# A change to a kernel

A Trainium2 kernel in raw Bass. Each change is traced through the code before it is run; then its result is given, and at the end why.

## The inputs

From the reference program:

~~~python
D_MODEL = 1024
BATCH = 1
SEQ = 1024
DEPTH = 1
DEC_BATCH = 8
DEC_SEQ = 4
PAST_LEN = 8192
PAGE_SIZE = 128
SSM_D_INNER = 1536
SSM_HEAD_DIM = 64
SSM_HEADS = SSM_D_INNER // SSM_HEAD_DIM
SSM_GROUPS = 4
SSM_HEADS_PER_GROUP = SSM_HEADS // SSM_GROUPS
SSM_STATE = 128
SSM_CONV = 4
SSM_CHUNK = 128
SSM_CONV_DIM = SSM_D_INNER + 2 * SSM_GROUPS * SSM_STATE
GM_WIDTH = 512
GM_GROUPS = 4
GM_GROUP_DIM = GM_WIDTH // GM_GROUPS
GM_CHUNK = 128
IN_DIM = SSM_D_INNER + SSM_CONV_DIM + SSM_HEADS + 2 * GM_WIDTH
MEM_LEN = 256
MEM_HEADS = 4
MEM_HEAD_DIM = D_MODEL // MEM_HEADS
MOE_GROUPS = 4
MOE_EXPERTS_PER_GROUP = 4
MOE_EXPERTS = MOE_GROUPS * MOE_EXPERTS_PER_GROUP
MOE_TOP_K = 2
MOE_D_FF = 512
MOE_BLOCK = 128
NORM_EPS = 1e-6
kernel_name = 'hybrid_ssd_gmlp_hmoe_decode_step'
~~~

The reference program's inputs, by name, type and shape:

~~~text
x_prompt: float32 [1, 1024, 1024]
x_sample: float32 [8, 4, 1024]
mem_prompt: float32 [1, 256, 1024]
state_ssm: float32 [1, 8, 24, 64, 128]
state_conv: float32 [1, 8, 3, 2560]
cache_mem_k: float32 [1, 8, 256, 4, 256]
cache_mem_v: float32 [1, 8, 256, 4, 256]
norm_mix: float32 [1, 1024]
w_in: float32 [1, 1024, 5144]
conv_w: float32 [1, 4, 2560]
conv_b: float32 [1, 2560]
dt_bias: float32 [1, 24]
a_log: float32 [1, 24]
d_skip: float32 [1, 24]
ssm_norm: float32 [1, 1536]
w_a_proj: float32 [1, 1536, 1024]
gm_ln_g: float32 [1, 512]
gm_ln_b: float32 [1, 512]
gm_ws: float32 [1, 4, 128, 128]
gm_bs: float32 [1, 4, 128]
w_b_proj: float32 [1, 512, 1024]
w_gate: float32 [1, 1024, 2048]
b_gate: float32 [1, 2048]
w_out: float32 [1, 1024, 1024]
norm_mem: float32 [1, 1024]
norm_memkv: float32 [1, 1024]
w_mem_q: float32 [1, 1024, 1024]
w_mem_k: float32 [1, 1024, 1024]
w_mem_v: float32 [1, 1024, 1024]
w_mem_o: float32 [1, 1024, 1024]
norm_ffn: float32 [1, 1024]
w_router_group: float32 [1, 1024, 4]
b_router_group: float32 [1, 4]
w_router_expert: float32 [1, 1024, 16]
b_router_expert: float32 [1, 4, 4]
w_expert_gate: float32 [1, 16, 1024, 512]
w_expert_up: float32 [1, 16, 1024, 512]
w_expert_down: float32 [1, 16, 512, 1024]
norm_final: float32 [1024]
~~~

## The kernel

This version passes the check below. Parts that the changes do not touch are left out, as marked.

~~~python
from contextlib import ExitStack
import numpy as np
import concourse.bass as bass
import concourse.mybir as mybir
from concourse.alu_op_type import AluOpType as ALU
ACT = mybir.ActivationFunctionType
AX = mybir.AxisListType.X
F32 = mybir.dt.float32
I32 = mybir.dt.int32
U32 = mybir.dt.uint32
F32R = mybir.dt.float32r
P = 128
# ... lines 13 to 15 left out
NB, LS = 8, 4
NS = NB * LS
T = SEQ + NS
# ... lines 19 to 22 left out
H, HD, G, R, N = 24, 64, 4, 6, 128
DI = H * HD
GW = R * HD
CONV = 4
CD = DI + 2 * G * N
CF = CD // P
XF = DI // P
GM = 512
GMF = GM // P
ML, MH, MD = 256, 4, 256
# ... lines 33 to 47 left out
    def __init__(self, eng, sem, base=0):
        self.eng, self.sem, self.base, self.n = eng, sem, base, 0
# ... lines 50 to 53 left out
def mid(ap, n):
    return ap.unsqueeze(1).to_broadcast([ap.shape[0], n, ap.shape[1]])
def last(ap, n):
    return ap.unsqueeze(2).to_broadcast([ap.shape[0], ap.shape[1], n])
# ... lines 58 to 75 left out
    def sem(self, name):
        s = self.nc.alloc_semaphore(name)
        self.sems.append(s)
        return s
# ... lines 80 to 86 left out
def stage_constants(g):
    nc, d = g.nc, g.d
    ps = g.psum
    with ExitStack() as ctx:
# ... lines 91 to 119 left out
        def _(pool):
# ... lines 121 to 124 left out
            nc.gpsimd.memset(g.rowmask[:], 1.0).then_inc(s_one, 1)
# ... lines 126 to 133 left out
            sel(g.colmask[:], g.colmask[:], [[-LS, NB], [1, NS]], ALU.is_ge, 0.0, 0, 0).then_inc(s_msk, 1)
            sel(g.rowmask[:], g.rowmask[:], [[-LS, NB]], ALU.is_ge, 0.0, 0, 1).then_inc(s_msk, 1)
# ... lines 136 to 142 left out
        def _(pe):
# ... lines 144 to 146 left out
            nc.tensor.transpose(ps[:, 1, 0:VEC_B], vb[:], g.ident[0:VEC_B, 0:VEC_B]).then_inc(s_tr, 1)
            for f in range(CF):
                tr = nc.tensor.transpose(ps[:, 2, f * 3 * NB:(f + 1) * 3 * NB], sc[:, f * P:(f + 1) * P],
                                         g.ident[0:3 * NB, 0:3 * NB])
            tr.then_inc(s_tr2, 1)
# ... lines 152 to 156 left out
        def _(dve):
# ... lines 158 to 163 left out
            nc.vector.tensor_copy(g.cst[:].rearrange("p f r -> p (f r)"), ps[:, 2, 0:CF * 3 * NB]).then_inc(s_ev, 1)
def stage_norm(g, tag, x, gain, dst, tiles, x_dram=None, rows_dram=None):
    nc, ps = g.nc, g.psum
    RING = 3
    assert tiles % RING == 0 or tiles < RING
    ring = min(RING, tiles)
    with ExitStack() as ctx:
# ... lines 171 to 203 left out
        def _(pool):
# ... lines 205 to 207 left out
            nc.gpsimd.tensor_scalar(ms[:], ss[:], 1.0 / D, EPS, ALU.mult, ALU.add).then_inc(s_ms, 1)
# ... lines 209 to 217 left out
        def _(act):
# ... lines 219 to 226 left out
            for t in range(tiles):
# ... lines 228 to 232 left out
                nc.scalar.activation(xn[:, q, :], x[:, t, :], ACT.Copy, scale=rstd[:, t:t + 1]).then_inc(s_xn, 1)
        @block.tensor
        def _(pe):
            for t in range(tiles):
# ... lines 237 to 240 left out
                for k in range(DK):
                    tr = nc.tensor.transpose(ps[:, 2 * q + k // 4, (k % 4) * P:(k % 4 + 1) * P],
                                             xn[:, q, k * P:(k + 1) * P], g.ident[:])
                tr.then_inc(s_tr, 1)
# ... lines 245 to 267 left out
def stage_rows(g):
    nc, ps, hT = g.nc, g.psum, g.R2T
# ... lines 270 to 272 left out
    with ExitStack() as ctx:
# ... lines 274 to 327 left out
        def _(pe):
            for j in range(NZ + 1):
                for c in range(NT):
# ... lines 331 to 343 left out
                    if n == NT:
                        pe.wait_ge(s_dte, 2)
                        for t in range(NT):
                            tr = nc.tensor.transpose(ps[:, 6, t * H:(t + 1) * H], dtT[:, t * P:(t + 1) * P],
                                                     g.ident[0:H, 0:H])
                        tr.then_inc(s_dt, 1)
# ... lines 350 to 366 left out
        def _(act):
            def softplus():
# ... lines 369 to 371 left out
                nc.scalar.activation(t1[:], t1[:], ACT.Exp, scale=-1.0).then_inc(s_act, 1)
# ... lines 373 to 380 left out
            def w_high(j):
                act.wait_ge(s_w[j % 2], 16 * (j // 2 + 1))
                for p in range(PW):
# ... lines 384 to 387 left out
                    nc.scalar.activation(piece(wh, p), raw(j, p), ACT.Copy).then_inc(s_wh, 1)
            def high(c):
                nc.scalar.activation(tile(hh, c), tile(hT, c), ACT.Copy).then_inc(s_hh, 1)
# ... lines 391 to 394 left out
            nc.scalar.activation(wdth[:], wdt[:], ACT.Copy).then_inc(s_dh, 1)
# ... lines 396 to 419 left out
        def _(dve):
# ... lines 421 to 424 left out
            def low(c):
                dve.wait_ge(s_hh, c + 1)
                nc.vector.tensor_tensor(tile(hl, c), tile(hT, c), tile(hh, c).bitcast(F32), ALU.subtract).then_inc(s_hl, 1)
# ... lines 428 to 468 left out
            for c in range(NT):
# ... lines 470 to 472 left out
                nc.vector.tensor_tensor(g.v[:, c, :], g.v[:, c, :], g.lnb[:], ALU.add).then_inc(s_vo, 1)
        @block.gpsimd
        def _(pool):
            pool.wait_ge(s_vm, NT)
            nc.gpsimd.tensor_scalar(rs[:], mv[:, :, 1], 1.0, EPS, ALU.mult, ALU.add).then_inc(s_vm, 1)
# ... lines 478 to 495 left out
def stage_turned(g):
    nc, ps = g.nc, g.psum
# ... lines 498 to 502 left out
    with ExitStack() as ctx:
# ... lines 504 to 516 left out
        s_st = g.sem("t_state_in")
# ... lines 518 to 545 left out
        def _(pe):
# ... lines 547 to 556 left out
            pe.wait_ge(s_ls, CF + 2)
            for r in range(3):
                if r:
                    pe.wait_ge(s_le, r)
                for k in range(8 if r < 2 else 4):
                    f = 8 * r + k
                    tr = nc.tensor.transpose(ps[0:27, 6 + k // 4, (k % 4) * P:(k % 4 + 1) * P],
                                             g.lasts[:, f, :], g.ident[:])
                tr.then_inc(s_lt, 1)
        @block.scalar
        def _(act):
            act.sem_inc(s_pf, 2)
            def high(f, n, q):
                act.wait_ge(s_w[q], n * 16)
                nc.scalar.activation(wh[:, q], w[:, q], ACT.Copy).then_inc(s_wh, 1)
# ... lines 572 to 594 left out
            for f in range(GMF):
                act.wait_ge(s_mm, CF + f + 1)
# ... lines 597 to 612 left out
            act.wait_ge(s_co, CF + 2)
            act.wait_ge(s_ls, CF + 2)
# ... lines 615 to 619 left out
            for q in range(2):
                act.wait_ge(s_sto[q], 16 * (CF // 2))
                act.wait_ge(s_gst[q], 16 * (GF // 2))
        @block.vector
        def _(dve):
            nc.vector.memset(cb[:, :, 0:CONV - 1], 0.0).then_inc(s_z, 1)
            dve.sem_inc(s_co, 2)
            dve.sem_inc(s_wl, 2)
# ... lines 628 to 632 left out
            with dve.Fori(0, CF // 2) as i:
                for q in range(2):
# ... lines 635 to 637 left out
                    dve.wait_ge(s_st, f + 1)
# ... lines 639 to 658 left out
        def _(pool):
            pool.sem_inc(s_ls, 2)
            with pool.Fori(0, CF // 2) as i:
                for q in range(2):
                    f = i * 2 + q
                    pool.wait_ge(s_co, f + 1)
                    nc.gpsimd.tensor_copy(sample_view(cb[:, q, :], 0, CONV - 1),
                                          g.cst[:, f, :].rearrange("p (b j) -> p b j", j=CONV - 1)).then_inc(s_st, 1)
# ... lines 667 to 670 left out
def stage_gmlp(g):
    nc, ps, d = g.nc, g.psum, g.d
    with ExitStack() as ctx:
# ... lines 674 to 699 left out
        def _(pe):
            pe.wait_ge(s_w, 16)
            for gg in range(G):
                tr = nc.tensor.transpose(ps[:, 0, gg * P:(gg + 1) * P], wr[:, gg, :], g.ident[:])
            tr.then_inc(s_tr, 1)
# ... lines 705 to 718 left out
        def _(dve):
# ... lines 720 to 723 left out
            nc.vector.tensor_tensor(ws[:], ws[:], mid(g.btri[:], G), ALU.mult).then_inc(s_wT, 1)
            for c in range(NT):
# ... lines 726 to 729 left out
                if c < NC:
                    nc.vector.tensor_tensor(s, src, g.bs[:], ALU.add).then_inc(s_sb, 1)
# ... lines 732 to 740 left out
def stage_ssd(g):
    nc, ps = g.nc, g.psum
    XW = R * HD
    TX, YO, RB, YD, ST, YT = 0, 1, 3, 5, 6, 7
    gain = VEC["ssm_norm"]
    STEPS = NC * G
    with ExitStack() as ctx:
# ... lines 748 to 753 left out
        xdd = g.sb("s_xdd", [P, 2, XW], ctx=ctx)
# ... lines 755 to 759 left out
        yn = g.sb("s_yn", [P, 2, XW], ctx=ctx)
        junk = g.sb("s_junk", [P, XW], ctx=ctx)
        h = g.sb("s_h", [P, G, XW], ctx=ctx)
# ... lines 763 to 766 left out
        s_tx, s_yo, s_rb, s_yd, s_st, s_yt = (g.sem("s_" + x) for x in (
# ... lines 768 to 772 left out
        s_xdd, s_hd, s_y3, s_yz, s_ms, s_rs, s_dtc = (g.sem("s_" + x) for x in (
            "xdd", "h_decayed", "y3", "yz", "mean", "rstd", "dta_chunk"))
        s_rl = g.sem("s_differences")
        s_ht, s_ho = g.sem("s_h_turned"), g.sem("s_h_rows_ready")
        block = ctx.enter_context(nc.Block("ssd"))
        def before(c, gg, k, first, do):
            if gg >= k:
                do(c, gg - k)
            elif not first:
                do(c - 1, gg - k + G)
# ... lines 783 to 786 left out
        def chunks(eng, body):
            body(0, True, False)
            with eng.Fori(1, NC - 1) as c:
# ... lines 790 to 792 left out
        def _(sp):
            def load(c, gg):
                x = g.x_scr[c].rearrange("p f t -> p f t")
                sp.dma_start(xin[:, gg, 0:3, :], x[:, 3 * gg:3 * gg + 3, :]).then_inc(s_in[gg], 16)
                sp.dma_start(xin[:, gg, 3:5, :], x[:, XF + gg:CF:G, :]).then_inc(s_in[gg], 16)
            def load_z(c, gg):
                sp.dma_start(zin[:, gg, :], g.z_scr[c][:, gg * XW:(gg + 1) * XW]).then_inc(s_zin[gg], 16)
# ... lines 800 to 802 left out
            with sp.Fori(1, NC) as c:
                for gg in range(G):
                    sp.wait_ge(s_yo, (c - 1) * 4 + gg + 1)
# ... lines 806 to 808 left out
            sp.wait_ge(s_ho, 1)
# ... lines 810 to 812 left out
        def _(pe):
            pe.wait_ge(s_dtc, 1)
            def front(c, gg):
# ... lines 816 to 819 left out
                for j in range(4):
                    tr = nc.tensor.transpose(ps[:, TX, j * P:(j + 1) * P], xb[:, j, :], g.ident[:])
                tr.then_inc(s_tx, 1)
                pe.wait_ge(s_y1, n + 1)
                pe.wait_ge(s_h, n + 1)
                nc.tensor.matmul(ps[:, YO + q, XW:XW + P], xb[:, 3, :], xb[:, 4, :], start=True, stop=True)
                nc.tensor.matmul(ps[:, YO + q, 0:XW], xb[:, 4, :], h[:, gg, :], start=True, stop=True).then_inc(s_yo, 1)
# ... lines 827 to 833 left out
            def turn(c, gg):
                n, q = c * 4 + gg, gg % 2
                pe.wait_ge(s_yn, n + G + 1)
                pe.wait_ge(s_ye, n)
                for j in range(3):
                    tr = nc.tensor.transpose(ps[:, YT, j * P:(j + 1) * P], yn[:, q, j * P:(j + 1) * P], g.ident[:])
                tr.then_inc(s_yt, 1)
            def back(c, gg):
                n, q = c * 4 + gg, gg % 2
                pe.wait_ge(s_att, n + 1)
                pe.wait_ge(s_y2, n)
                for r in range(R):
                    mm = nc.tensor.matmul(ps[:, YD, r * HD:(r + 1) * HD], att[:, q, r, :],
                                          xdt[:, q, r * HD:(r + 1) * HD], start=True, stop=True)
                mm.then_inc(s_yd, 1)
                pe.wait_ge(s_xdd, n + 1)
                pe.wait_ge(s_h, n + G)
                nc.tensor.matmul(ps[:, ST, 0:XW], xrb[:, q, XW:XW + P], xdd[:, q, :], start=True,
# ... lines 852 to 863 stand in the diff
                after(4, m, turn)
            pe.wait_ge(s_h, STEPS + G)
            pe.wait_ge(s_ye, STEPS)
            for j in range(XF):
                tr = nc.tensor.transpose(ps[:, j // 4, (j % 4) * P:(j % 4 + 1) * P],
                                         h[:, j // 3, (j % 3) * P:(j % 3 + 1) * P], g.ident[:])
            tr.then_inc(s_ht, 1)
        @block.scalar
        def _(act):
            act.sem_inc(s_st, 2)
            act.sem_inc(s_yd, 2)
            act.sem_inc(s_yn, G)
            def rows(c, gg):
                n, q = c * 4 + gg, gg % 2
                act.wait_ge(s_tx, n + 1)
                act.wait_ge(s_st, n + 1)
                nc.scalar.copy(xrb[:, q, :], ps[:, TX, :]).then_inc(s_xr, 1)
                act.wait_ge(s_rb, n + 1)
                act.wait_ge(s_yd, n + 1)
                for r in range(R):
                    e = nc.scalar.activation(att[:, q, r, :], ps[:, RB + r // 3, (r % 3) * P:(r % 3 + 1) * P],
                                             ACT.Relu, bias=g.acs[:, c, gg * R + r:gg * R + r + 1], scale=-1.0)
                e.then_inc(s_rl, 1)
                act.wait_ge(s_rl, n + 1)
                nc.scalar.activation(att[:, q], att[:, q], ACT.Exp, scale=-1.0).then_inc(s_e, 1)
            def squares(c, gg):
# ... lines 890 to 893 left out
                nc.scalar.activation(junk[:], yz[:, gg, :], ACT.Square, scale=XW ** -0.5,
                                     accum_out=ss[:, gg:gg + 1]).then_inc(s_ss, 1)
            def scale(c, gg):
# ... lines 897 to 900 left out
                nc.scalar.activation(yn[:, q, :], yz[:, gg, :], ACT.Copy, scale=rs[:, gg:gg + 1]).then_inc(s_yn, 1)
            def write(c, gg):
                n = c * 4 + gg
                act.wait_ge(s_yt, n + 1)
                for j in range(3):
                    f = 3 * gg + j
                    a = nc.scalar.activation(g.yT[:, f, bass.ds(c * P, P)], ps[:, YT, j * P:(j + 1) * P],
                                             ACT.Copy, scale=g.vecb[:, gain + f:gain + f + 1])
                a.then_inc(s_ye, 1)
            def body(c, first, last):
                for gg in range(G):
                    rows(c, gg)
                    before(c, gg, 3, first, scale)
                    before(c, gg, 2, first, squares)
                    before(c, gg, 4, first, write)
            chunks(act, body)
            for m in range(4):
                after(3, m, scale)
                after(2, m, squares)
                after(4, m, write)
            act.wait_ge(s_ht, 1)
            nc.scalar.copy(ho.rearrange("p f n -> p (f n)"),
                           ps[:, 0:3, :].rearrange("p b t -> p (b t)")).then_inc(s_ho, 1)
        @block.vector
        def _(dve):
            nc.vector.memset(h[:], 0.0).then_inc(s_h, G)
            dve.sem_inc(s_y1, 2)
            def hd(ap):
                return ap.rearrange("p (r d) -> p r d", d=HD)
            def front(c, gg):
                n, q = c * 4 + gg, gg % 2
                dve.wait_ge(s_yo, n + 1)
                nc.vector.tensor_tensor(cbm[:, q, :], ps[:, YO + q, XW:XW + P], g.tri[:], ALU.mult).then_inc(s_cbm, 1)
                if not (isinstance(c, int) and c == 0 and gg < 2):
                    dve.wait_ge(s_yz, n - 1)
                nc.vector.tensor_tensor(hd(y[:, q, :]), hd(ps[:, YO + q, 0:XW]),
                                        last(g.eacs[:, c, gg * R:(gg + 1) * R], HD), ALU.mult).then_inc(s_y1, 1)
                dve.wait_ge(s_xr, n + 1)
                dve.wait_ge(s_yd, n + 1)
                nc.vector.tensor_tensor(hd(xdt[:, q, :]), hd(xrb[:, q, 0:XW]),
                                        last(g.dt[:, c, gg * R:(gg + 1) * R], HD), ALU.mult)
                nc.vector.tensor_tensor(hd(xsk[:, q, :]), hd(xrb[:, q, 0:XW]),
                                        last(g.dskip[:, gg * R:(gg + 1) * R], HD), ALU.mult)
                dve.wait_ge(s_e, n + 1)
                dve.wait_ge(s_cbm, n + 1)
                nc.vector.tensor_tensor(att[:, q], att[:, q], mid(cbm[:, q, :], R), ALU.mult).then_inc(s_att, 1)
            def back(c, gg):
# ... lines 948 to 950 left out
                nc.vector.tensor_tensor(y[:, q, :], y[:, q, :], ps[:, YD, 0:XW], ALU.add).then_inc(s_y2, 1)
                dve.wait_ge(s_st, n + 3)
                dve.wait_ge(s_hd, n + 1)
                nc.vector.tensor_tensor(h[:, gg, :], h[:, gg, :], ps[:, ST, 0:XW], ALU.add).then_inc(s_h, 1)
            def body(c, first, last):
                for gg in range(G):
# ... lines 957 to 959 left out
                    elif not first:
# ... lines 961 to 964 left out
        def _(pool):
# ... lines 966 to 969 left out
            def front(c, gg):
                n, q = c * 4 + gg, gg % 2
                pool.wait_ge(s_xr, n + 1)
                pool.wait_ge(s_st, n + 1)
                nc.gpsimd.tensor_tensor(hd(xdd[:, q, :]), hd(xrb[:, q, 0:XW]),
                                        last(g.dte[:, c, gg * R:(gg + 1) * R], HD), ALU.mult).then_inc(s_xdd, 1)
                pool.wait_ge(s_yo, n + 1)
                pool.wait_ge(s_h, n + 1)
                nc.gpsimd.tensor_tensor(hd(h[:, gg, :]), hd(h[:, gg, :]),
                                        last(g.etot[:, c, gg * R:(gg + 1) * R], HD), ALU.mult).then_inc(s_hd, 1)
            def gated(c, gg):
# ... lines 981 to 983 left out
                nc.gpsimd.tensor_tensor(yz[:, gg, :], y[:, q, :], xsk[:, q, :], ALU.add).then_inc(s_y3, 1)
# ... lines 985 to 987 left out
            def rstd(c, gg):
                n = c * 4 + gg
                pool.wait_ge(s_ss, n + 1)
                nc.gpsimd.tensor_tensor(ss[:, gg:gg + 1], ss[:, gg:gg + 1], g.eps[:, 0:1], ALU.add).then_inc(s_ms, 1)
                pool.wait_ge(s_ms, n + 1)
                nc.gpsimd.tensor_tensor(rs[:, gg:gg + 1], ss[:, gg:gg + 1], g.mhalf[:, 0:1], ALU.pow).then_inc(s_rs, 1)
            def body(c, first, last):
                for gg in range(G):
                    if gg == 0 and not first:
# ... lines 997 to 999 left out
                    before(c, gg, 3, first, rstd)
                    before(c, gg, 1, first, gated)
                    if gg == 2 and not last:
                        pool.wait_ge(s_rb, c * 4 + 2)
                        keep_dta(c + 1, 0)
            keep_dta(0, 0)
            keep_dta(0, 1)
            chunks(pool, body)
            for m in range(3):
                after(3, m, rstd)
                after(1, m, gated)
def stage_ssd_sample(g):
    nc, ps, c = g.nc, g.psum, NC
    XW = R * HD
    gain = VEC["ssm_norm"]
    h_in = g.d["state_ssm"][0].rearrange("b h p n -> b (h p) n")
    with ExitStack() as ctx:
        xr = g.sb("q_rows", [NS, CD - G * N], ctx=ctx)
        xdt = g.sb("q_xdt", [NS, DI], ctx=ctx)
        xdd = g.sb("q_xdd", [NS, DI], ctx=ctx)
        xsk = g.sb("q_xskip", [NS, DI], ctx=ctx)
# ... lines 1021 to 1028 stand in the diff
        et = g.sb("q_etot", [P, XF, NB], ctx=ctx)
        y = g.sb("q_y", [NS, DI], ctx=ctx)
# ... lines 1031 to 1037 stand in the diff
        s_v = g.sem("q_vector")
        s_g = g.sem("q_pool")
        s_ht = g.sem("q_h_turned")
        s_hc = g.sem("q_hT_ready")
        s_dx = g.sem("q_dta_spread")
        s_cm = g.sem("q_c_masked_ready")
        s_yo = g.sem("q_yoff")
        s_ys = g.sem("q_yoff_added")
        s_hd = g.sem("q_h_decayed_ready")
        s_st = g.sem("q_state_product")
        s_hn = g.sem("q_h_new")
        s_yd, s_yz, s_ms, s_yn, s_tail = (g.sem("q_" + x) for x in (
            "ydiag", "y_gated", "mean", "y_normed", "y_chain"))
# ... lines 1051 to 1072 stand in the diff
        def _(pe):
            for f in range(XF + G):
                nc.tensor.transpose(ps[0:NS, f // 4, (f % 4) * P:(f % 4 + 1) * P], g.xbs[:, f, :], g.ident[:])
            for gg in range(G):
                nc.tensor.matmul(ps[0:NS, 4, gg * NS:(gg + 1) * NS], g.xbs[:, XF + gg, :], g.xbs[:, XF + G + gg, :],
                                 start=True, stop=True)
            for h in range(H):
                at = h * NS
                nc.tensor.matmul(ps[0:NS, 5 + at // BANK, at % BANK:at % BANK + NS],
                                 g.dta[0:NS, c, h:h + 1].to_broadcast([NS, NS]), g.btri[:], start=True, stop=True)
            for j in range(XF):
                if j == 0:
                    pe.wait_ge(s_dx, 1)
                mm = nc.tensor.matmul(ps[:, 7, j * NB:(j + 1) * NB], y[:, j * P:(j + 1) * P], g.rowmask[:],
                                      start=True, stop=True)
            mm.then_inc(s_p, 1)
            pe.wait_ge(s_v, 5)
            pe.wait_ge(s_g, 1)
            for h in range(H):
                at = h * HD
                mm = nc.tensor.matmul(ps[0:NS, at // BANK, at % BANK:at % BANK + HD], att[:, h, :],
# ... lines 1094 to 1120 stand in the diff
        @block.scalar
        def _(act):
            act.wait_ge(s_p, 1)
            nc.scalar.copy(xr[:], ps[0:NS, 0:4, :].rearrange("p b t -> p (b t)")).then_inc(s_a, 1)
# ... lines 1125 to 1138 stand in the diff
                                         accum_out=ss[:, gg:gg + 1])
            a.then_inc(s_a, 1)
            act.wait_ge(s_p, 3)
            for f in range(XF):
                nc.scalar.activation(g.yT[:, f, SEQ:T], ps[:, 0, f * NS:(f + 1) * NS], ACT.Copy,
                                     scale=g.vecb[:, gain + f:gain + f + 1])
# ... lines 1145 to 1167 stand in the diff
        def _(dve):
            nc.vector.tensor_copy(y[:].rearrange("p (h d) -> p h d", d=HD),
                                  last(g.dta[0:NS, c, :], HD)).then_inc(s_dx, 1)
            dve.wait_ge(s_p, 1)
            for h0_, n_, b_ in ((0, 16, 5), (16, 8, 6)):
                op = nc.vector.tensor_tensor(att[:, h0_:h0_ + n_, :],
                                             ps[0:NS, b_, 0:n_ * NS].rearrange("p (h t) -> p h t", t=NS),
                                             last(g.acs[0:NS, c, h0_:h0_ + n_], NS), ALU.subtract)
            ch = Chain(dve, s_dx, 1)
            ch.done(op)
            ch = Chain(dve, s_v)
            ch.done(nc.vector.tensor_scalar(att[:], att[:], 0.0, None, ALU.min))
            ch.done(nc.vector.tensor_tensor(cbm[:], ps[0:NS, 4, 0:G * NS].rearrange("p (g t) -> p g t", t=NS),
                                            mid(g.btri[:], G), ALU.mult))
            dve.wait_ge(s_a, 3)
            for gg in range(G):
                a = att[:, gg * R:(gg + 1) * R, :]
                op = nc.vector.tensor_tensor(a, a, mid(cbm[:, gg, :], R), ALU.mult)
            ch.done(op)
            ch.done(nc.vector.tensor_tensor(xdt[:].rearrange("p (h d) -> p h d", d=HD),
# ... lines 1188 to 1205 stand in the diff
            y3 = y[:].rearrange("p (h d) -> p h d", d=HD)
            tc = Chain(dve, s_tail)
            tc.done(nc.vector.tensor_tensor(y3, y3, last(g.eacs[0:NS, c, :], HD), ALU.mult))
            tc.done(nc.vector.tensor_tensor(y[:], y[:], yd[:], ALU.add))
            tc.done(nc.vector.tensor_tensor(y[:], y[:], xsk[:], ALU.add))
            nc.vector.tensor_tensor(y[:], y[:], zin, ALU.mult).then_inc(s_yz, 1)
            dve.wait_ge(s_a, 4)
            nc.vector.tensor_scalar(ss[:], ss[:], 1.0 / XW, EPS, ALU.mult, ALU.add).then_inc(s_ms, 1)
            dve.wait_ge(s_g, 2)
            nc.vector.tensor_tensor(y[:].rearrange("p (g w) -> p g w", w=XW), y[:].rearrange("p (g w) -> p g w", w=XW),
                                    last(ss[:], XW), ALU.mult).then_inc(s_yn, 1)
def stage_merge(g):
    nc, ps, d = g.nc, g.psum, g.d
    yh, yl = g.y_parts
    uh, ul = g.u_parts
    KT = XF + GMF
    wa = d["w_a_proj"][0].rearrange("(k p) n -> p k n", p=P)
    wb = d["w_b_proj"][0].rearrange("(k p) n -> p k n", p=P)
    KS = (slice(0, XF), slice(XF, KT))
    with ExitStack() as ctx:
# ... lines 1226 to 1237 left out
        s_st = [g.sem(f"m_stored{i}") for i in range(2)]
# ... lines 1239 to 1242 left out
        def _(sp):
# ... lines 1244 to 1246 left out
            with sp.Fori(0, DK // 2) as i:
# ... lines 1248 to 1254 left out
            for s in range(2):
                sp.wait_ge(s_st[s], 16 * (DK // 2))
        @block.tensor
        def _(pe):
            def product(m, q, acts):
# ... lines 1260 to 1262 left out
                kt = GMF if q else XF
                for n in range(3):
                    x = slice(n * SLAB, (n + 1) * SLAB)
                    for k in range(kt):
                        if n == 0:
                            acts(k)
                        j = (XF if q else 0) + k
# ... lines 1270 to 1273 left out
            product(1, 1, lambda k: pe.wait_ge(s_sl, XF + k + 1))
            with pe.Fori(1, DK) as f:
# ... lines 1276 to 1278 left out
        def _(act):
            def w_high(f, q):
                act.wait_ge(s_w[q], f * 16 + 16)
                act.wait_ge(s_mm, f * 2 + q + 1)
                nc.scalar.activation(wh[:, KS[q]], w[:, KS[q]], ACT.Copy).then_inc(s_wh, 1)
            act.sem_inc(s_mm, 2)
            for q in range(2):
                w_high(0, q)
            for t in range(KT):
                src, dst = (g.yT[:, t], yh[:, t]) if t < XF else (g.uT[:, t - XF], uh[:, t - XF])
                nc.scalar.activation(dst, src, ACT.Copy).then_inc(s_sh, 1)
            def tile(i, s, more):
# ... lines 1291 to 1295 left out
                act.dma_start(g.merged_scr[f], mo[:, s, :]).then_inc(s_st[s], 16)
            with act.Fori(0, DK // 2 - 1) as i:
# ... lines 1298 to 1302 left out
        def _(dve):
# ... lines 1304 to 1312 left out
            dve.sem_inc(s_wl, 2)
            dve.sem_inc(s_pr, 2)
# ... lines 1315 to 1330 left out
        def _(pool):
            with pool.Fori(0, DK // 2) as i:
                for s in range(2):
                    f = i * 2 + s
                    pool.wait_ge(s_pr, f * 2 + 4)
                    pool.wait_ge(s_st[s], i * 16)
                    nc.gpsimd.tensor_tensor(mo[:, s, :], gt[:, 0, :], gt[:, 1, :], ALU.add).then_inc(s_ad, 1)
def stage_add_rows(g, tag, act_T, w_dram, x, x_dram=None, act_dram=None):
    nc, ps = g.nc, g.psum
    wv = w_dram.rearrange("(k p) n -> p k n", p=P)
    with ExitStack() as ctx:
# ... lines 1342 to 1344 left out
        s_a = g.sem(tag + "_act_loaded")
# ... lines 1346 to 1350 left out
        def _(sp):
            if act_dram is not None:
                sp.dma_start(act_T[:, :, 0:T], act_dram.rearrange("k p t -> p k t")).then_inc(s_a, 16)
# ... lines 1354 to 1366 left out
        def _(pe):
            if act_dram is not None:
                pe.wait_ge(s_a, 16)
# ... lines 1370 to 1381 left out
        def _(dve):
            if x_dram:
                dve.wait_ge(s_x, 16 * len(x_dram))
            for j in range(2):
                for c in range(NT):
# ... lines 1387 to 1389 left out
                    nc.vector.tensor_tensor(o, o, ps[:, n % 4, :], ALU.add).then_inc(s_ad, 1)
def stage_mem_kv(g, mT, kT, vr):
    nc, ps, d = g.nc, g.psum, g.d
    wk = d["w_mem_k"][0].rearrange("(k p) n -> p k n", p=P)
    wv = d["w_mem_v"][0].rearrange("(k p) n -> p k n", p=P)
    with ExitStack() as ctx:
# ... lines 1396 to 1413 left out
        def _(pe):
# ... lines 1415 to 1425 left out
            for k in range(DK):
                for t in range(MT):
                    tr = nc.tensor.transpose(ps[:, 4 + k // 2, (k % 2) * ML + t * P:(k % 2) * ML + (t + 1) * P],
                                             kr[:, t, k * P:(k + 1) * P], g.ident[:])
            tr.then_inc(s_tr, 1)
        @block.scalar
        def _(act):
            for j in range(4):
                for t in range(MT):
# ... lines 1435 to 1437 left out
                    nc.scalar.copy(dst, ps[:, n % 4, :]).then_inc(s_ev, 1)
# ... lines 1439 to 1443 left out
def stage_query(g, hT, qT):
    nc, ps = g.nc, g.psum
    wq = g.d["w_mem_q"][0].rearrange("(k p) n -> p k n", p=P)
    with ExitStack() as ctx:
# ... lines 1448 to 1459 left out
        def _(act):
            act.sem_inc(s_pf, 2)
# ... lines 1462 to 1466 left out
def stage_attention(g, qT, kT, vr, oT):
    nc, ps = g.nc, g.psum
    S, PT, O = 0, 2, 4
    with ExitStack() as ctx:
# ... lines 1471 to 1483 left out
        first = 2 * T // P
        @block.sync
        def _(sp):
            sp.wait_ge(s_zr, 1)
            sp.dma_start(g.moe_scr[first * P:NSLOT, :].rearrange("(b p) n -> p b n", p=P),
                         mid(zr[:], NBLK - first)).then_inc(s_zf, 16)
# ... lines 1490 to 1503 left out
        def _(pe):
            pe.sem_inc(s_s, MH)
# ... lines 1506 to 1513 left out
            def turn(c, h):
                n, q = c * 4 + h, h % 2
                pe.wait_ge(s_pn, n + 1)
                pe.wait_ge(s_pc, n + 1)
                for t in range(MT):
                    tr = nc.tensor.transpose(ps[:, PT + q, t * P:(t + 1) * P], pr[:, q, t * P:(t + 1) * P], g.ident[:])
                tr.then_inc(s_pt, 1)
# ... lines 1521 to 1545 left out
        def _(act):
            act.sem_inc(s_e, 2)
            act.sem_inc(s_oc, 2)
# ... lines 1549 to 1570 left out
        def _(dve):
            dve.sem_inc(s_pt, 2)
            dve.sem_inc(s_pc, 2)
# ... lines 1574 to 1601 left out
def stage_attention_sample(g, qT, oT):
    nc, ps, d = g.nc, g.psum, g.d
    k_in = d["cache_mem_k"][0].rearrange("b m h e -> b m (h e)")
    v_in = d["cache_mem_v"][0].rearrange("b m h e -> b m (h e)")
    KT, S, PT, O = 0, 4, 5, 6
    with ExitStack() as ctx:
# ... lines 1608 to 1633 left out
        def _(pe):
            with pe.Fori(0, NB // 2) as i:
                for s in range(2):
# ... lines 1637 to 1640 left out
                    for k in range(DK):
                        for t in range(MT):
                            at = (k % 2) * ML + t * P
                            tr = nc.tensor.transpose(ps[:, KT + k // 2, at:at + P], kr[:, s, t, k * P:(k + 1) * P],
                                                     g.ident[:])
                    tr.then_inc(s_tr, 1)
# ... lines 1647 to 1656 left out
                    for t in range(MT):
                        tr = nc.tensor.transpose(ps[:, PT, t * P:(t + 1) * P], pr[:, t * P:(t + 1) * P], g.ident[:])
                    tr.then_inc(s_pt, 1)
# ... lines 1660 to 1702 left out
    nc, ps, d = g.nc, g.psum, g.d
# ... lines 1704 to 1874 left out
def stage_experts(g, m):
    nc, ps, d = g.nc, g.psum, g.d
    X, GA, UP, HT, DN = 0, 2, 3, 4, 5
    out_v = g.moe_scr.rearrange("(b p) n -> b p n", p=P)
    with ExitStack() as ctx:
# ... lines 1880 to 1896 left out
        s_wh, s_wl, s_dh, s_dl, s_res, s_xt, s_xh, s_xl, s_g, s_u, s_sg, s_h, s_ht, s_hh, s_hl, s_dn, s_oc, s_o, s_of = (
# ... lines 1898 to 1908 left out
        def each_block(eng, plain, last_of):
            def expert(e, final):
                first, n = start(eng, e), more(eng, e)
# ... lines 1912 to 1942 left out
        def _(pool):
            pool.wait_ge(s_t, 16)
            def gather(b):
                pool.wait_ge(s_xt, b + 1)
                pool.sem_inc(s_go, 1)
                nc.gpsimd.tensor_copy(idx[:], tab[:, bass.ds(b, 1)]).then_inc(s_ix, 1)
                pool.wait_ge(s_ix, b + 1)
                pool.sem_inc(s_go, 1)
# ... lines 1951 to 1953 left out
            def finish(b):
                pool.wait_ge(s_oc, b + 1)
                pool.sem_inc(s_go, 1)
                nc.gpsimd.dma_start(out_v[b], ob[:]).then_inc(s_o, 16)
                pool.wait_ge(s_o, b * 16 + 16)
                pool.sem_inc(s_of, 1)
# ... lines 1960 to 1967 left out
            pool.sem_inc(s_go, 1)
        @block.tensor
        def _(pe):
            pe.sem_inc(s_xt, 1)
            def turn(b):
                pe.wait_ge(s_x, b * 16 + 16)
                pe.wait_ge(s_xl, b)
                for k in range(DK):
                    tr = nc.tensor.transpose(ps[:, X + k // 4, (k % 4) * P:(k % 4 + 1) * P],
                                             xb[:, k * P:(k + 1) * P], g.ident[:])
                tr.then_inc(s_xt, 1)
# ... lines 1979 to 2003 left out
            def turn_h(b):
                pe.wait_ge(s_h, b + 1)
                pe.wait_ge(s_hl, b)
                for k in range(FK):
                    tr = nc.tensor.transpose(ps[:, HT, k * P:(k + 1) * P], hh[:, k * P:(k + 1) * P], g.ident[:])
                tr.then_inc(s_ht, 1)
# ... lines 2010 to 2029 left out
        def _(act):
# ... lines 2031 to 2046 left out
            def h_high(b):
                act.wait_ge(s_ht, b + 1)
# ... lines 2049 to 2133 left out
def stage_final(g, x, m):
    nc = g.nc
    RING = 3
    with ExitStack() as ctx:
# ... lines 2138 to 2145 left out
        s_a, s_x, s_ss, s_ms, s_rs, s_y = (g.sem("f_" + x_) for x_ in (
# ... lines 2147 to 2186 left out
        def _(dve):
            def add(c):
# ... lines 2189 to 2211 left out
def build(nc, d, out, stages=99):
# ... lines 2213 to 2228 left out
    with g.ctx as top:
        g.psum = top.enter_context(nc.psum_tensor("psum", [P, 8, BANK], F32))
        g.ident = g.sb("ident", [P, P])
# ... lines 2232 to 2236 left out
        g.colmask = g.sb("colmask", [P, NB, NS])
        g.rowmask = g.sb("rowmask", [NS, NB])
# ... lines 2239 to 2243 left out
        g.big, big_at = g.sb_at("big", [P, 2 * NT * D])
# ... lines 2245 to 2268 left out
            g.xbs = g.sb("xbs", [P, CF, NS], ctx=mix)
# ... lines 2270 to 2364 left out
~~~

## The check

Each version is built for the chip and then run in the instruction-level simulator with its race detector on. The run must end, and the outputs must be finite and agree with the reference within bounds. A version can fail by a data race, a semaphore race, a deadlock, NaN or inf, wrong values, a read of memory that it has not written, or a refusal by the build. The simulator fills memory that was never written with NaN and refuses most reads of bytes that still belong to an earlier tile. The race detector takes semaphore waits and drains, with what follows from them, as order. Queue order serves between TensorE's matmuls and transposes, except in the row-tile case below; on another engine it does not order a compute instruction's write after an earlier compute instruction's read, whatever the distance. It also counts as data races, when nothing orders them, two engines on one PSUM bank and 32-partition quadrant, reads included; two matmuls from different row tiles of one tiling mode into one bank and quadrant; and two Pool instructions in which different Q7 cores both read or both write the same 16 partitions, the cores being counted from each operand's start partition. A wait on an engine's compute instruction covers its earlier compute instructions. Most reads of SBUF or PSUM bytes last written under another tensor's name are refused, padding included.

## Change 1, to the kernel above

~~~diff
--- before.py
+++ after.py
@@ -852,12 +852,12 @@
                                  stop=True).then_inc(s_st, 1)
             def body(c, first, last):
                 for gg in range(G):
+                    before(c, gg, 4, first, turn)
                     if gg < G - 1:
                         front(c, gg + 1)
                     elif not last:
                         front(c + 1, 0)
                     back(c, gg)
-                    before(c, gg, 4, first, turn)
             front(0, 0)
             chunks(pe, body)
             for m in range(4):
@@ -1021,8 +1021,12 @@
         zin = xr[:, 0:DI]
         bm = g.big[0:NS, 0:NB * G * N].rearrange("p (b n) -> p b n", b=NB)
         H0 = NB * G * N
-        h0 = g.big[:, H0:H0 + 2 * DI].rearrange("p (s f n) -> p s f n", s=2, n=N)
-        hT = g.big[:, H0 + 2 * DI:H0 + 3 * DI]
+        RING = 4
+        h0 = g.big[:, H0:H0 + RING * DI].rearrange("p (s f n) -> p s f n", s=RING, n=N)
+        hnew = g.big[:, H0 + RING * DI:H0 + (RING + 2) * DI].rearrange("p (s f n) -> p s f n", s=2, n=N)
+        hT = g.big[:, H0 + (RING + 2) * DI:H0 + (RING + 3) * DI].rearrange("p (f w) -> p f w", f=2)
+        HF, HG = XF // 2, G // 2
+        TB, YO, ST = (0, 2), 4, 6
         cm = g.sb("q_c_masked", [P, 2, G, NS], ctx=ctx)
         cbm = g.sb("q_cb", [NS, G, NS], ctx=ctx)
         att = g.sb("q_att", [NS, H, NS], ctx=ctx)
@@ -1031,7 +1035,8 @@
         yd = g.sb("q_ydiag", [NS, DI], ctx=ctx)
         ss = g.sb("q_ss", [NS, G], ctx=ctx)
         s_z = g.sem("q_z_loaded")
-        s_h0 = [g.sem(f"q_h0_loaded{i}") for i in range(2)]
+        s_bm = g.sem("q_b_masked")
+        s_h0 = [g.sem(f"q_h0_loaded{i}") for i in range(RING)]
         s_ho = [g.sem(f"q_h_stored{i}") for i in range(2)]
         s_p = g.sem("q_products")
         s_a = g.sem("q_act")
@@ -1051,22 +1056,17 @@
         block = ctx.enter_context(nc.Block("ssd_sample"))
         @block.sync
         def _(sp):
-            for s in range(2):
-                sp.dma_start(h0[:, s], h_in[s].rearrange("(j p) n -> p j n", p=P)).then_inc(s_h0[s], 16)
+            for n in range(RING):
+                sp.dma_start(h0[:, n], h_in[n].rearrange("(j p) n -> p j n", p=P)).then_inc(s_h0[n], 16)
             sp.wait_ge(s_v, 5)
             sp.wait_ge(s_g, 1)
             sp.dma_start(zin, g.z_scr[c][0:NS, :]).then_inc(s_z, 16)
-            def store(n, s):
-                sp.wait_ge(s_hn, n + 1)
-                sp.dma_start(g.out["ssm_s"][n].rearrange("(j p) n -> p j n", p=P), h0[:, s]).then_inc(s_ho[s], 16)
-            with sp.Fori(0, NB // 2 - 1) as i:
-                for s in range(2):
-                    store(i * 2 + s, s)
-                for s in range(2):
-                    sp.wait_ge(s_ho[s], i * 16 + 16)
-                    sp.dma_start(h0[:, s], h_in[i * 2 + s + 2].rearrange("(j p) n -> p j n", p=P)).then_inc(s_h0[s], 16)
-            for s in range(2):
-                store(NB - 2 + s, s)
+            for n in range(NB):
+                sp.wait_ge(s_hn, n * 2 + 2)
+                sp.dma_start(g.out["ssm_s"][n].rearrange("(j p) n -> p j n", p=P), hnew[:, n % 2]).then_inc(s_ho[n % 2], 16)
+                if n + RING < NB:
+                    sp.dma_start(h0[:, n % RING], h_in[n + RING].rearrange("(j p) n -> p j n", p=P)
+                                 ).then_inc(s_h0[n % RING], 16)
             for s in range(2):
                 sp.wait_ge(s_ho[s], 16 * (NB // 2))
         @block.tensor
@@ -1094,27 +1094,38 @@
                                       xdt[:, at:at + HD], start=True, stop=True)
             mm.then_inc(s_p, 1)
             pe.wait_ge(s_yd, 1)
-            with pe.Fori(0, NB // 2) as i:
-                for s in range(2):
-                    n = i * 2 + s
-                    pe.wait_ge(s_h0[s], i * 16 + 16)
-                    pe.wait_ge(s_hn, n)
-                    for j in range(XF):
-                        tr = nc.tensor.transpose(ps[:, j // 4, (j % 4) * P:(j % 4 + 1) * P], h0[:, s, j, :], g.ident[:])
-                    tr.then_inc(s_ht, 1)
-                    pe.wait_ge(s_hc, n + 1)
+            def turn(n, f):
+                if f == 0:
+                    pe.wait_ge(s_h0[n % RING], 16 * (n // RING + 1))
+                pe.wait_ge(s_hc, 2 * n + f + 1)
+                for j in range(HF):
+                    tr = nc.tensor.transpose(ps[:, TB[f] + j // 4, (j % 4) * P:(j % 4 + 1) * P],
+                                             h0[:, n % RING, f * HF + j, :], g.ident[:])
+                tr.then_inc(s_ht, 1)
+            def products(n, f):
+                m = 2 * n + f
+                pe.wait_ge(s_hc, m + 3)
+                if f == 0:
                     pe.wait_ge(s_cm, n + 1)
-                    pe.wait_ge(s_ys, n)
-                    for gg in range(G):
-                        mm = nc.tensor.matmul(ps[0:NS, 3 + gg, 0:XW], cm[:, s, gg, :], hT[:, gg * XW:(gg + 1) * XW],
-                                              start=True, stop=True)
-                    mm.then_inc(s_yo, 1)
-                    for j in range(XF):
-                        mm = nc.tensor.matmul(ps[:, j // 4, (j % 4) * P:(j % 4 + 1) * P], xdd[:, j * P:(j + 1) * P],
-                                              bm[:, n, (j // 3) * N:(j // 3 + 1) * N], start=True, stop=True)
-                    mm.then_inc(s_st, 1)
+                pe.wait_ge(s_ys, m)
+                for k in range(HG):
+                    mm = nc.tensor.matmul(ps[0:NS, YO + k, 0:XW], cm[:, n % 2, f * HG + k, :],
+                                          hT[:, f, k * XW:(k + 1) * XW], start=True, stop=True)
+                mm.then_inc(s_yo, 1)
+                pe.wait_ge(s_hn, m)
+                for j in range(HF):
+                    t = f * HF + j
+                    mm = nc.tensor.matmul(ps[:, ST + j // 4, (j % 4) * P:(j % 4 + 1) * P], xdd[:, t * P:(t + 1) * P],
+                                          bm[:, n, (t // 3) * N:(t // 3 + 1) * N], start=True, stop=True)
+                mm.then_inc(s_st, 1)
+            pe.wait_ge(s_bm, 1)
+            turn(0, 0)
+            for m in range(2 * NB):
+                if m + 1 < 2 * NB:
+                    turn((m + 1) // 2, (m + 1) % 2)
+                products(m // 2, m % 2)
             pe.wait_ge(s_yn, 1)
-            pe.wait_ge(s_hn, NB)
+            pe.wait_ge(s_hn, 2 * NB)
             for f in range(XF):
                 tr = nc.tensor.transpose(ps[:, 0, f * NS:(f + 1) * NS], y[:, f * P:(f + 1) * P], g.ident[0:NS, 0:NS])
             tr.then_inc(s_p, 1)
@@ -1125,14 +1136,21 @@
             nc.scalar.activation(et[:].rearrange("p j b -> p (j b)"), ps[:, 7, 0:XF * NB], ACT.Exp).then_inc(s_a, 1)
             act.wait_ge(s_v, 1)
             nc.scalar.activation(att[:], att[:], ACT.Exp).then_inc(s_a, 1)
+            act.wait_ge(s_a, 1)
+            for b in range(NB):
+                a = nc.scalar.activation(bm[:, b, :], xr[:, DI:DI + G * N], ACT.Copy, scale=g.rowmask[:, b:b + 1])
+            a.then_inc(s_bm, 1)
             act.wait_ge(s_p, 2)
             nc.scalar.copy(yd[:], ps[0:NS, 0:3, :].rearrange("p b t -> p (b t)")).then_inc(s_yd, 1)
-            with act.Fori(0, NB // 2) as i:
-                for s in range(2):
-                    n = i * 2 + s
-                    act.wait_ge(s_ht, n + 1)
-                    act.wait_ge(s_yo, n)
-                    nc.scalar.copy(hT, ps[:, 0:3, :].rearrange("p b t -> p (b t)")).then_inc(s_hc, 1)
+            act.sem_inc(s_hc, 2)
+            act.sem_inc(s_yo, 2)
+            with act.Fori(0, NB) as n:
+                for f in range(2):
+                    m = n * 2 + f
+                    act.wait_ge(s_ht, m + 1)
+                    act.wait_ge(s_yo, m + 1)
+                    nc.scalar.copy(hT[:, f, :], ps[:, TB[f]:TB[f] + 2, :].rearrange("p b t -> p (b t)")[:, 0:HF * P]
+                                   ).then_inc(s_hc, 1)
             act.wait_ge(s_yz, 1)
             for gg in range(G):
                 a = nc.scalar.activation(xdt[:, gg * XW:(gg + 1) * XW], y[:, gg * XW:(gg + 1) * XW], ACT.Square,
@@ -1145,23 +1163,21 @@
         @block.gpsimd
         def _(pool):
             pool.wait_ge(s_a, 1)
-            for b in range(NB):
-                nc.gpsimd.tensor_scalar(bm[:, b, :], xr[:, DI:DI + G * N], g.rowmask[:, b:b + 1], None, ALU.mult)
             x3 = xr[:, 0:DI].rearrange("p (h d) -> p h d", d=HD)
             nc.gpsimd.tensor_tensor(xdd[:].rearrange("p (h d) -> p h d", d=HD), x3,
                                     last(g.dte[0:NS, c, :], HD), ALU.mult)
             nc.gpsimd.tensor_tensor(xsk[:].rearrange("p (h d) -> p h d", d=HD), x3,
                                     last(g.dskip[0:NS, :], HD), ALU.mult).then_inc(s_g, 1)
             pool.wait_ge(s_a, 2)
-            with pool.Fori(0, NB // 2) as i:
-                for s in range(2):
-                    n = i * 2 + s
-                    pool.wait_ge(s_yo, i * 2)
-                    nc.gpsimd.tensor_tensor(cm[:, s], g.xbs[:, XF + G:CF, :], mid(g.colmask[:, n, :], G),
-                                            ALU.mult).then_inc(s_cm, 1)
-                    pool.wait_ge(s_h0[s], i * 16 + 16)
-                    pool.wait_ge(s_ht, n + 1)
-                    nc.gpsimd.tensor_tensor(h0[:, s], h0[:, s], last(et[:, :, n], N), ALU.mult).then_inc(s_hd, 1)
+            for n in range(NB):
+                pool.wait_ge(s_yo, n * 2)
+                nc.gpsimd.tensor_tensor(cm[:, n % 2], g.xbs[:, XF + G:CF, :], mid(g.colmask[:, n, :], G),
+                                        ALU.mult).then_inc(s_cm, 1)
+                pool.wait_ge(s_h0[n % RING], 16 * (n // RING + 1))
+                for f in range(2):
+                    pool.wait_ge(s_ht, n * 2 + f + 1)
+                    o = h0[:, n % RING, f * HF:(f + 1) * HF]
+                    nc.gpsimd.tensor_tensor(o, o, last(et[:, f * HF:(f + 1) * HF, n], N), ALU.mult).then_inc(s_hd, 1)
             pool.wait_ge(s_ms, 1)
             nc.gpsimd.tensor_tensor(ss[:], ss[:], g.mhalf[0:NS, 0:G], ALU.pow).then_inc(s_g, 1)
         @block.vector
@@ -1188,18 +1204,22 @@
                                             xr[:, 0:DI].rearrange("p (h d) -> p h d", d=HD),
                                             last(g.dt[0:NS, c, :], HD), ALU.mult))
             ch.done(nc.vector.memset(y[:], 0.0))
-            with dve.Fori(0, NB // 2) as i:
-                for s in range(2):
-                    n = i * 2 + s
-                    dve.wait_ge(s_yo, n + 1)
-                    dve.wait_ge(s_ys, n)
-                    yv = y[:].rearrange("p (g w) -> p g w", w=XW)
-                    nc.vector.tensor_tensor(yv, yv, ps[0:NS, 3:7, 0:XW], ALU.add).then_inc(s_ys, 1)
-                    dve.wait_ge(s_st, n + 1)
-                    dve.wait_ge(s_hd, n + 1)
-                    nc.vector.tensor_tensor(h0[:, s].rearrange("p j n -> p (j n)"), h0[:, s].rearrange("p j n -> p (j n)"),
-                                            ps[:, 0:3, :].rearrange("p b t -> p (b t)"), ALU.add).then_inc(s_hn, 1)
-            dve.wait_ge(s_ys, NB)
+            for n in range(NB):
+                for f in range(2):
+                    m = n * 2 + f
+                    dve.wait_ge(s_yo, m + 3)
+                    dve.wait_ge(s_ys, m)
+                    yv = y[:, f * HG * XW:(f + 1) * HG * XW].rearrange("p (g w) -> p g w", w=XW)
+                    nc.vector.tensor_tensor(yv, yv, ps[0:NS, YO:YO + HG, 0:XW], ALU.add).then_inc(s_ys, 1)
+                    dve.wait_ge(s_st, m + 1)
+                    dve.wait_ge(s_hd, m + 1)
+                    if f == 0 and n >= 2:
+                        dve.wait_ge(s_ho[n % 2], 16 * (n // 2))
+                    nc.vector.tensor_tensor(hnew[:, n % 2, f * HF:(f + 1) * HF].rearrange("p j n -> p (j n)"),
+                                            h0[:, n % RING, f * HF:(f + 1) * HF].rearrange("p j n -> p (j n)"),
+                                            ps[:, ST:ST + 2, :].rearrange("p b t -> p (b t)")[:, 0:HF * P],
+                                            ALU.add).then_inc(s_hn, 1)
+            dve.wait_ge(s_ys, 2 * NB)
             dve.wait_ge(s_yd, 1)
             dve.wait_ge(s_g, 1)
             dve.wait_ge(s_z, 16)
~~~

### Trace

1. Hunks in order.
   - Hunk 1 (`stage_ssd`, PE body): `before(c, gg, 4, first, turn)` moves ahead of `front` and `back`. It touches bank YT=7, `yn`, s_yn, s_ye, s_yt.
   - Hunk 2: `h0` becomes 4 slots in `g.big`; `hnew` (2 slots) is new; `hT` is split in halves. HF=6, HG=2, TB=(0,2), YO=4, ST=6.
   - Hunk 3: s_bm is new and s_h0 has four entries.
   - Hunk 4 (SP): preload of 4, a store from `hnew`, a reload of `h0`.
   - Hunk 5 (PE): `turn`/`products` on half samples, m=0..15.
   - Hunk 6 (ACT): `bm` moves here; prologue increments of 2 to s_hc and s_yo; 16 half copies.
   - Hunk 7 (Pool): `bm` removed; decay by halves.
   - Hunk 8 (DVE): adds by halves, with the result in `hnew`.

2. Hunk 1: can the earlier turn starve? At PE step m, turn(m-4) needs scale(m-4), which ACT runs in its step m-1 after rows(m-1).
   - rows(m-1) needs front(m-1), issued at PE step m-2. Its s_st and s_yd waits for m, with base 2, need back up to m-3.
   - squares(m-4) is at ACT step m-2. write(m-6) there needs turn(m-6), from PE step m-2.
   - rstd(m-4) is in Pool step m-1, whose front waits s_st m, so back(m-3). gated(m-2) there needs back(m-2), already issued.

   Nothing printed needs front(m+1) or back(m). Some lines of gated and Pool's body are left out. No cycle appears.

3. Does the move lose order? turn still waits `s_yn, n + G + 1` (yn written) and `s_ye, n` (YT read out), so its own accesses are guarded. s_yt now covers less PE work. The next writer on ACT, rows(m+1), waits s_st and s_yd at m+2, meaning back(m-1) is complete. That covers PE's reads of xrb and att in slot q. Through PE's s_att and s_xdd waits it also covers DVE's xdt/xsk reads and Pool's xdd read. The order does not hang on s_yt.

4. Space in `g.big`: 2*9*1024 = 18432 columns. H0 = 8*4*128 = 4096, plus 7*1536 = 10752, gives 14848. It fits. Whether an aliasing tensor lives in columns 8704 to 14848 stands in left-out lines. Within the stage, `h0` ends at 10240, `hnew` at 13312, `hT` at 14848, with no overlap.

5. `bm` on ACT: `act.wait_ge(s_a, 1)` orders the read of `xr` after its copy. The scale `g.rowmask[:, b:b+1]` is [32,1], and Copy with a pointer scale is a form already used. The mask is 0/1, so values are exact. Does the z load over `xr[:, 0:DI]` collide? bm reads columns from 1536 on, and zin is 0..1535. PE waits `s_bm, 1` before the loop. The removed Pool writes were covered by s_g, which still covers xdd and xsk. s_a numbering stays 1, 2, 3, 4 because bm increments s_bm.

6. PSUM handover. PE waits s_v 5, so DVE has read banks 4, 5 and 6. It waits s_yd 1, so ACT has read banks 0 to 3 and 7. In the loop turn uses 0,1 or 2,3; YO uses 4,5; ST uses 6,7. Six blocks give 512 + 256 columns, and the copies read exactly 768, all written. The Trainium skill's PSUM page calls for guarding by bank and quadrant; each pair here has its own banks.

7. s_hc by hand, base 2.
   - turn(m) waits m+1: m=0 has 1 and m=1 has 2, both from the prologue. m=2 waits 3, which is copy 0 out of banks 0,1. m=15 waits 16, which is copy 13.
   - products(m) waits m+3: m=0 waits 3 (copy 0), m=15 waits 18 = 2+16.

   All increments come from ACT in order.

8. s_yo, base 2 from ACT plus PE's. Could the wait `s_yo, n*2` be met by differing increments? PE's first s_yo needs s_hc 3, whose copy follows ACT's `sem_inc(s_yo, 2)`, so the prologue always comes first.
   - ACT m=0 and m=1 need 1 and 2. At m=2, 3 means product 0 is done with hT half 0.
   - Pool n=2 needs 4, so products 0 and 1 are done and cm slot 0 is free. n=7 needs 14, so products 0..11, samples 0 to 5.
   - DVE waits m+3: 3 at first, 18 at last.

9. YO and ST reuse: `pe.wait_ge(s_ys, m)` and `pe.wait_ge(s_hn, m)` put DVE's reads of half m-1 first. Group f*2+k pairs with hT columns k*384 of half f, and DVE adds into y from f*768. t=f*6+j picks bm group t//3. These match. Is the memset of y ordered before the first add, where `s_ys, 0` is empty? DVE's s_yo 3 follows PE's `s_v, 5`, and the memset is fifth in the chain.

10. h0 life. Pool decays half m in place after s_ht m+1, so PE has read it. DVE reads after s_hd m+1. SP reloads slot n%4 after s_hn 2n+2, which follows PE, Pool and DVE uses. Sample 4 waits s_h0[0] at 32, sample 7 s_h0[3] at 32. The second 16 cannot race the first waits, since s_hn 2n+2 lies behind both PE's and Pool's.

11. hnew life. n=0,1 write fresh slots. n=2 and n=3 wait 16 on their slot, n=7 waits 48, which is stores 1, 3, 5. The f=1 half follows on the same engine after that wait. Each store is issued after both halves (s_hn 2, 4, ..., 16). SP ends at 64 on each semaphore.

12. Deadlock? Before products(m), PE issues turn(m+1), which needs copy m-1, which needs products(m-3).
    - turn(8) stands before products(7) and needs load 4, issued after s_hn 2, hence products(1).
    - turn(14) needs load 7 after s_hn 8, hence products(7).
    - Pool's cm(n) follows decay 2n-1, needing turn(2n-1), issued before products(2n-2).
    - DVE at n=2 waits for store 0, issued at s_hn 2.

    Each chain points backwards.

13. Tail. PE waits s_hn 16, and its last s_hc wait of 18 covers ACT's reading of bank 0. DVE waits s_ys 16. Pool's operands all start at partition 0, so cores match. `o` and the broadcast et are both [128,6,128]. DVE's h add has one PSUM input.

14. Weighing. No fault was reached. The riskiest new access is the reload of `h0[:, n % RING]` beside PE, Pool and DVE, closed by `sp.wait_ge(s_hn, n * 2 + 2)`. Next is the two-source s_yo, closed by `pe.wait_ge(s_hc, m + 3)`. Residual risk lies in left-out lines on `g.big` aliases and the unseen parts of the SSD pipeline. The forecast is a pass.

Verdict before the run: it passes the check (chance of passing: 86 in 100).

### Result

The version passed the check.

## Why change 1 passed

A near version failed with a data race:

~~~text
RaceCondition: Single-core race (core 0)
READ(q_rows) without proper synchronization with prior op WRITE(q_rows) which is Activation instruction #756, but this READ is only synchronized with Activation instructions through #755.
Prior Instruction I-4678 : ACT TensorCopy wait:S[q_products]>=1 out=[dt.float32@q_rows_set:[[2048, 32], [1, 2048]]] in=[dt.float32@psum_set:[[4096, 32], [1, 2048]]]  update:S[q_act]++1
Current Instruction I-4682 : ACT Activation out=[dt.float32@big_set:[[18432, 32], [1, 512]]] in=[dt.float32@q_rows_set+1536:[[2048, 32], [1, 512]], 0, dt.float32@rowmask_set:[[8, 32], [1, 1]], 0] func=ActivationFunctionType.Copy 
~~~

From that version to this one:

~~~diff
--- before.py
+++ after.py
@@ -1137,4 +1137,5 @@
             act.wait_ge(s_v, 1)
             nc.scalar.activation(att[:], att[:], ACT.Exp).then_inc(s_a, 1)
+            act.wait_ge(s_a, 1)
             for b in range(NB):
                 a = nc.scalar.activation(bm[:, b, :], xr[:, DI:DI + G * N], ACT.Copy, scale=g.rowmask[:, b:b + 1])
~~~

The place where this could most easily have broken is the new reader of `xr` on ScalarE. The `bm` copies moved there from Pool, where `pool.wait_ge(s_a, 1)` stood in front of them. `xr` is written by `nc.scalar.copy(xr[:], ...).then_inc(s_a, 1)`, so writer and reader now share one queue.

The near version lacks only `act.wait_ge(s_a, 1)`. Its message names the pair: I-4678, the copy that writes `q_rows`, and I-4682, an Activation that reads `q_rows_set+1536` with `rowmask` as scale, "only synchronized with Activation instructions through #755", one short of #756. The `s_v` wait between them does not help: VectorE reaches its first `s_v` increment through `s_p`, without waiting for that copy.

The deciding rule, shown by the message, is that ScalarE queue order does not order a read after an earlier write; a wait on the writer's increment does. The Trainium skill's VectorE page says the same of same-engine read-after-write, and measured stale reads between consecutive instructions. There one intervening VectorE instruction removed the effect. Here two ScalarE `Exp` instructions intervene, so harm on a chip is unclear (not run).

The trace in hindsight. The forecast was right. Step 5 decided it: it quotes `act.wait_ge(s_a, 1)` and says that it orders the read of `xr` after its copy, which is the pair in the near version's message. 

The recount agrees: turn 15 waits 16 on `s_hc`, so copy 13; Pool's n=7 waits 14 on `s_yo`, so products 0 to 11; `hT` ends at column 14848.

Step 4 took the width of `g.big` from a constant not printed; the message's stride of 18432 confirms it. The pass settles, for the simulator, the open doubts about aliases in `g.big` (step 4) and the partly unseen `gated` and Pool body (step 2).

To carry over. When work moves onto the engine that produces its input, check that a wait that covers the producer's write, or an explicit drain, still precedes the read: on ScalarE, queue position does not replace the wait that the old engine had.
